# A change to a kernel

A Trainium2 kernel in raw Bass. Each change is traced through the code before it is run; then its result is given, and at the end why.

## The inputs

From the reference program:

~~~python
D_MODEL = 1024
BATCH = 1
SEQ = 512
DEPTH = 2
HEAD_DIM = 64
A_HEADS = 8
A_KV_HEADS = 2
B_GROUPS = ((128, 1), (512, 4), (2048, 16))
B_HEADS_PER_GROUP = 4
B_HEADS = len(B_GROUPS) * B_HEADS_PER_GROUP
GRID_W = 64
ROPE_THETA = 10000.0
Q_BLOCK = 128
N_EXPERTS = 16
N_GROUPS = 4
EXPERTS_PER_GROUP = N_EXPERTS // N_GROUPS
TOP_K = 2
D_EXPERT = 256
LN_EPS = 1e-5
RMS_EPS = 1e-6
DN_ALPHA = (2.0 * DEPTH) ** 0.25
DN_BETA = (8.0 * DEPTH) ** -0.25
A_Q = A_HEADS * HEAD_DIM
A_KV = A_KV_HEADS * HEAD_DIM
B_W = B_HEADS * HEAD_DIM
B_OUT = B_HEADS_PER_GROUP * HEAD_DIM
N_IN = A_Q + 2 * A_KV + 3 * B_W + 2 * D_MODEL
IN_SPLITS = (A_Q, A_Q + A_KV, A_Q + 2 * A_KV, A_Q + 2 * A_KV + B_W,
             A_Q + 2 * A_KV + 2 * B_W, A_Q + 2 * A_KV + 3 * B_W)
EPS = 1e-6
D_FF = 4 * D_MODEL
N_EVEN = (DEPTH + 1) // 2
N_ODD = DEPTH // 2
CHUNK = 128
BLOCK_Q = 128
REL_BUCKETS = 32
REL_MAX_DIST = 128
N_BIAS_HEADS = 8
SSD_D_INNER = D_MODEL
SSD_HEAD_DIM = 64
SSD_GROUPS = 4
def setup_inputs(seed=0):
    out = dict(first_inputs(seed))
    for name, value in second_inputs(seed + 1).items():
        if name != "x":
            out[name + "_2"] = value
    return out
def setup_inputs(seed=0):
    import zlib
    import numpy as np
    out = dict(_drawn_inputs(seed))
    spreads = {}
    factors = {'b_ada': 3.191,
     'q_norm_g': 8.0,
     'k_norm_g': 21.918,
     'router_bias': 2.669,
     'e_conv_b_2': 5.899,
     'e_D_2': 16.072,
     'o_sinks_2': 8.0}
    for name, (base, spread) in spreads.items():
        noise = np.random.default_rng([zlib.crc32(name.encode()), seed]).standard_normal(out[name].shape)
        drawn = base * np.exp(spread * noise) if base else spread * noise
        out[name] = jnp.asarray(drawn.astype(out[name].dtype))
    for name, factor in factors.items():
        out[name] = (out[name] * factor).astype(out[name].dtype)
    return out
~~~

## The kernel

This version passes the check below. Parts that the changes do not touch are left out, as marked.

~~~python
import itertools
import math
from contextlib import ExitStack, contextmanager
import numpy as np
import concourse.bass as bass
from concourse import mybir
F32 = mybir.dt.float32
F32R = mybir.dt.float32r
ALU = mybir.AluOpType
ACT = mybir.ActivationFunctionType
AX = mybir.AxisListType.X
P = 128
S = 512
NT = S // P
D = 1024
# ... lines 16 to 32 left out
SSD_HEADS, SSD_GROUPS, SSD_STATE = 16, 4, 128
# ... lines 34 to 37 left out
def fresh(name):
    return f"{name}_{next(_serial)}"
# ... lines 40 to 47 left out
def stage(nc, names):
    nc.reset_free_semaphores(sorted(nc.free_semaphores))
    with ExitStack() as c:
        sems = [c.enter_context(nc.semaphore(fresh(n))) for n in names.split()]
        with nc.Block() as block:
            yield (block, *sems)
        nums = sorted(s.num for s in sems)
        assert nums == list(range(nums[0], nums[-1] + 1))
        nc.multi_engine_barrier(nc.engines, sems_to_clear=range(nums[0], nums[-1] + 1))
def bcast(ap, axis, n):
    u = ap.unsqueeze(axis)
    return u.to_broadcast([n if i == axis else d for i, d in enumerate(u.shape)])
def chain(pe, out, lhs, rhs, ks, first=True, last=True):
    for i, k in enumerate(ks):
        mm = pe.matmul(out, lhs(k), rhs(k), start=first and i == 0, stop=last and i == len(ks) - 1)
# ... lines 63 to 70 left out
def warm_up(k, pe, bank, n=12):
    for _ in range(n):
        pe.matmul(k.ps[:, bank, 0:P], k.ident[:], k.ident[:], start=True, stop=True)
class Weights:
    NAMES = "half0_landed half1_landed high_done low_done half_read"
# ... lines 76 to 172 left out
        self.nc, self.A, self.K = nc, A, K
        sb = lambda n, s: c.enter_context(nc.sbuf_tensor(fresh(n), s, F32))
# ... lines 175 to 180 left out
        self.ps = c.enter_context(nc.psum_tensor("ps", [P, 8, 512], F32))
        self.sums = nc.dram_tensor("mod_sums", [2, P, 32 * P], F32, kind="Internal").ap()
# ... lines 183 to 198 left out
        raw = lambda i, a, b: self.ring[:, i, 0:a * b].rearrange("p (k n) -> p k n", k=a)
# ... lines 200 to 202 left out
def split_products(pe, W, u, i, outs, weight, other, ks, weight_left, first=True, last=True):
# ... lines 204 to 212 left out
def feature_unit(k, pe, W, hT, u, b, before=None):
    for i in range(2):
        if before is not None:
            before(i)
        wv = [W.part(a, i, KD, 256) for a in range(2)]
        split_products(pe, W, u, i, [k.ps[:, 4 * b + 2 * i + m, :] for m in range(2)], lambda a, m, q: wv[a][:, q, m * P:(m + 1) * P],
                       lambda a, m, q: hT[a][:, q, :], range(KD), True).then_inc(W.read, 1)
def token_unit(k, pe, W, hT, u, b, n, kt=KD, before=None):
# ... lines 221 to 227 left out
def start_up(k, x_source, w, b):
    nc, A = k.nc, k.A
    with ExitStack() as c:
        craw = c.enter_context(nc.sbuf_tensor(fresh("craw"), [P, 2, KD], F32))
        slots = c.enter_context(nc.sbuf_tensor(fresh("first_slots"), [P, 4, KD, 512], F32))
        acc = c.enter_context(nc.sbuf_tensor(fresh("first_acc"), [P, 4, 512], F32))
        H = 8
# ... lines 235 to 297 left out
class SideColumns:
    NAMES = "cols0_landed cols1_landed cols_sum cols_step"
    COUNT = 12
    def __init__(self, k, c, sems, which, width):
        self.k, self.which, self.width = k, which, width
        self.landed, (self.sum, self.step) = sems[0:2], sems[2:4]
        self.slots = c.enter_context(k.nc.sbuf_tensor(fresh("cols_slots"), [P, 2, KD, width], F32))
        self.acc = c.enter_context(k.nc.sbuf_tensor(fresh("cols_acc"), [P, self.COUNT * width], F32))
# ... lines 306 to 311 left out
        V, slot, acc, cond = self.k.nc.vector, self.slots[:, i], self.acc[:, bass.ds(at, self.width)], self.k.cond[:, self.which, :]
# ... lines 313 to 319 left out
    NAMES = ("row_landed rows_made row_out tile_done y_out half_sq y_sum y_root x_added x_sq x_root in_made turned high_out low_out "
             "gate_out hand_step")
    def __init__(self, k, c, sems, y, out, xn, junk, sums=None, gains=None, rows=None, whole=False, late_rows=None):
        sb = lambda name, s: c.enter_context(k.nc.sbuf_tensor(fresh(name), s, F32))
        self.k, self.y, self.out, self.xn, self.junk, self.sums, self.gains, self.whole = k, y, out, xn, junk, sums, gains, whole
# ... lines 325 to 334 left out
        ps = self.k.ps
# ... lines 336 to 359 left out
        for r, bank in zip((4, 5), self.gate_banks()):
# ... lines 361 to 418 left out
        V, y, x = self.k.nc.vector, self.y[:, t, :], self.k.x[:, t, :]
# ... lines 420 to 424 left out
        V, xn = self.k.nc.vector, self.xn[:, t % 2, :]
# ... lines 426 to 513 left out
    link = Link(dve, hand.step)
    link.n = hand.started
# ... lines 516 to 556 left out
    NAMES = "start_done gated sq_made ms_made rooted y_made turned high_out low_out head_step"
    def __init__(self, k, c, sems, src, out, nh, before=None, after=None, column=None, row=None, squares=None):
        sb = lambda name, s: c.enter_context(k.nc.sbuf_tensor(fresh(name), s, F32))
        self.k, self.src, self.out, self.nh, self.before, self.after, self.column, self.row = k, src, out, nh, before, after, column, row
# ... lines 561 to 564 left out
        self.link = None
# ... lines 566 to 570 left out
        self.link = Link(dve, self.step)
# ... lines 572 to 591 left out
    def scaled(self, dve, t):
        V, y, m = self.k.nc.vector, self.src[:, t, :], self.ms[:, t, :]
        dve.wait_ge(self.rooted, t + 1)
        self.link(V.reciprocal(m, m))
        if self.row is not None:
            V.scalar_tensor_tensor(y, y, m, self.row, ALU.mult, ALU.mult).then_inc(self.y_made, 1)
            return
        ins = V.tensor_tensor(self.per_head(y), self.per_head(y), bcast(m, 2, D // self.nh), ALU.mult)
        if self.after is not None:
            self.link(ins)
            ins = V.tensor_tensor(y, y, self.after[:, t, :], ALU.mult)
        ins.then_inc(self.y_made, 1)
# ... lines 604 to 622 left out
        V, cols = self.k.nc.vector, slice(t * P, (t + 1) * P)
# ... lines 624 to 634 left out
        W = Weights(k, sems[0:5])
        out = pair_of(nc, c, "normedT", [P, KD, S])
        H = Heads(k, c, sems[5:15], out=out, **heads)
# ... lines 638 to 747 left out
        W = Weights(k, sems[0:5])
# ... lines 749 to 804 left out
class SidePieces:
    NAMES = "piece0_landed piece1_landed piece2_landed piece3_landed sum0_stored sum1_stored piece_used piece_step"
    WIDTH, ROWS = 512, 2
    EACH = KD // ROWS
    def __init__(self, k, c, sems, which, src, dst, slots=4):
        self.n = slots
        self.k, self.which, self.src, self.dst = k, which, src, dst
        self.landed, self.stored, (self.used, self.step) = sems[0:4], sems[4:6], sems[6:8]
        self.slots = c.enter_context(k.nc.sbuf_tensor(fresh("pieces"), [P, self.n, self.ROWS, self.WIDTH], F32))
        self.acc = c.enter_context(k.nc.sbuf_tensor(fresh("piece_sums"), [P, 2, self.WIDTH], F32))
# ... lines 815 to 824 left out
        V, (s, r) = self.k.nc.vector, divmod(j, self.EACH)
        slot, acc, cond = self.slots[:, j % self.n], self.acc[:, s % 2, :], self.k.cond[:, self.which(s), :]
# ... lines 827 to 846 left out
    NAMES = "b_landed sums_landed ones_done b_done sum_done mod_done"
    def __init__(self, k, c, sems, sums, b, n, out, plus_one, gains, acc=None, banks=(6, 7)):
        sb = lambda n_, s: c.enter_context(k.nc.sbuf_tensor(fresh(n_), s, F32))
        self.k, self.sums, self.b, self.n, self.out, self.plus_one, self.gains = k, sums, b, n, out, plus_one, gains
        self.b_landed, self.landed, self.ones_done, self.b_done, self.sum_done, self.mod_done = sems
        self.acc = sb("sums", [P, n, P]) if acc is None else acc
        self.raw, self.ones, self.bcol = sb("braw", [n + 16, P]), sb("ones_m", [P, 1]), sb("bcol", [P, n + 16])
# ... lines 854 to 878 left out
        V, k, n, nr, bcol, out = self.k.nc.vector, self.k, self.n, self.nr, self.bcol, self.out
# ... lines 880 to 889 left out
    NAMES = "router_landed w_split"
    def __init__(self, k, c):
        sb = lambda n, s, t=F32: c.enter_context(k.nc.sbuf_tensor(fresh(n), s, t))
        self.k = k
        self.wr, self.wp = sb("wr", [P, KD, N_EXP]), pair_of(k.nc, c, "wr", [P, KD, N_EXP])
        self.rb, self.before = sb("rb", [P, N_EXP]), sb("before_sb", [P, 4, 4])
        self.steps, self.first_of, self.tri = sb("steps", [P, STEPS]), sb("first_of", [P, N_EXP, N_EXP]), sb("tri_sb", [P, P])
# ... lines 897 to 907 left out
        V = self.k.nc.vector
# ... lines 909 to 916 left out
def norm_to_hT(k, out, rms, eps, scale, shift, affine=None, store=None, src=None, mod=None, router=None, ahead=None, reload=None):
# ... lines 918 to 922 left out
        sb = lambda n, s: c.enter_context(nc.sbuf_tensor(fresh(n), s, F32))
        xn = k.ring[:].rearrange("p b n -> p (b n)").rearrange("p (t d) -> p t d", t=NT)
        ex, st, mv = sb("less_high", [P, 4, S]), sb("stats", [P, NT, 2, 6]), sb("mv", [P, NT, 2])
# ... lines 926 to 1108 left out
        sb = lambda n, s: c.enter_context(nc.sbuf_tensor(fresh(n), s, F32))
# ... lines 1110 to 1113 left out
        cs = sb("cs", [P, 2, NT, 32])
# ... lines 1115 to 1118 left out
        W = Weights(k, sems[0:5])
# ... lines 1120 to 1267 left out
    back = k.scratch[0:S * 256]
# ... lines 1269 to 1284 left out
def attention(k, units, loads=(), space=None, late=(), ahead=None):
    nc = k.nc
    with ExitStack() as c:
        sb = lambda n, s: c.enter_context(nc.sbuf_tensor(fresh(n), s, F32))
        idle = k.ring[:].rearrange("p b n -> p (b n)").rearrange("p (a n) -> p a n", a=8) if space is None else space
        pr, sc, pT = idle[:, 0:4], idle[:, 4:6], idle[:, 6:8]
        bank = (0, 1, 6, 7)
# ... lines 1292 to 1295 left out
        block, s_ready, max_done, exp_done, t_ready, t_out, o_ready, o_out, step, moved = c.enter_context(
            stage(nc, "s_ready max_done exp_done t_ready t_out o_ready o_out step moved"))
        N = len(units)
        n_moved = 16 * sum(len(pairs) for pairs in loads)
        first_bias = next((i for i, u in enumerate(units) if u.get("bias") is not None), N)
        W = lambda u: units[u]["k"].shape[-1]
# ... lines 1302 to 1400 left out
def branches(k, w_in, wa, wb, wo, hT, T, tail_of, sums, b, g1, g2, w_side):
# ... lines 1402 to 1406 left out
    with ExitStack() as c:
# ... lines 1408 to 1411 left out
        ones = sb("ones_b", [P, P])
        M, f, t1 = sb("Mx", [P, 16]), sb("fg", [P, 3, 16]), sb("t1c", [P, 16])
# ... lines 1414 to 1642 left out
def moe(k, l, hT, wg, wu, wd, grow, router):
    nc = k.nc
    G = N_EXP // EPG
    U = BlockUnits()
    with ExitStack() as c:
        sb = lambda n, s, t=F32: c.enter_context(nc.sbuf_tensor(fresh(n), s, t))
        rb, before, first_of, tri = router.rb, router.before, router.first_of, router.tri
        more_rows, overflow, first_row, to_overflow = (router.steps[:, a:b] for a, b in ((0, 3), (3, 10), (10, 26), (26, 42)))
        ones, ident_r = sb("ones_r", [P, P]), sb("ident_r", [P, P], F32R)
# ... lines 1652 to 1670 left out
        raw = lambda s: raw_sep[:, U.slot(s), :] if U.slot(s) < 2 else k.ring[:, U.slot(s) - 2, :]
# ... lines 1672 to 1981 left out
def first_layer(k, l, last_store):
    nc, A = k.nc, k.A
    kp = lambda ap: ap.rearrange("l (k p) n -> l p k n", p=P)[l]
    sums, next_sums = k.sums[0], k.sums[1]
    WIDE = SidePieces.WIDTH
    with ExitStack() as c:
        sb = lambda n, s: c.enter_context(nc.sbuf_tensor(fresh(n), s, F32))
        g1, g2 = sb("g1row", [P, D]), sb("g2row", [P, D])
        with ExitStack() as m:
            hT = pair_of(nc, m, "hT", [P, KD, S])
            T = {"qa": m.enter_context(nc.sbuf_tensor(fresh("qa"), [P, NT, 512], F32))}
            with ExitStack() as q:
# ... lines 1994 to 2004 left out
                with ExitStack() as b:
                    band, cls = (b.enter_context(nc.sbuf_tensor(fresh(n), s, F32)) for n, s in (("band", [P, 3, BG, 256]), ("cls", [P, 2, BG, P])))
# ... lines 2007 to 2034 left out
def dilated_units(T, band, cls):
    units = []
    for t in range(NT):
        for h in range(BG):
            p0, u = 64 * (h % 2), T["U0"][:, t, h, :]
            units.append(dict(q=T["q0T"][p0:p0 + 64, h // 2, t * P:(t + 1) * P],
                              k=T["k0T"][p0:p0 + 64, h // 2, t * P:t * P + 256],
                              bias=band[:, 0 if t == 0 else 2 if t == NT - 1 else 1, h, :],
                              v=[T["v0"][:, t + j, h * HD:(h + 1) * HD] for j in range(2)],
                              out=u[:, 0:HD], l=u[:, HD:HD + 1], m=u[:, HD + 1:HD + 2]))
            for g in range(2):
                u = T[f"U{g + 1}"][:, t, h, :]
                i = 2 * g + h // 2
                units.append(dict(q=T["qcT"][p0:p0 + 64, i, t * P:(t + 1) * P], k=T["kcT"][p0:p0 + 64, i, t * P:(t + 1) * P],
                                  bias=cls[:, g, h, :], v=[T["vc"][:, t, (4 * g + h) * HD:(4 * g + h + 1) * HD]],
# ... lines 2050 to 2056 left out
def project(k, w, hT, plan, loads=(), side_of=None, slots=3, ahead=None):
    nc = k.nc
    N = len(plan)
    with ExitStack() as c:
# ... lines 2061 to 2129 left out
        def _(dve):
            dve.nop().then_inc(W.low, 2)
            def move_out(u):
                _c, n, major, f, dst = plan[u]
                if f == "silu" or major == "few":
                    if u:
                        dve.wait_ge(free_dve, u)
                    dve.nop().then_inc(free_dve, 1)
# ... lines 2138 to 2142 left out
                last.then_inc(free_dve, 1)
# ... lines 2144 to 2152 left out
            dve.wait_ge(free_dve, N)
def conv_projection(k, w, hT, xbc, z, T, side_of, ahead):
    nc, A = k.nc, k.A
    plan = [(3072, SSD_HEADS, "few")] + [(1024 + 512 * s, 512, "xbc") for s in range(4)] + [(512 * s, 512, "z") for s in range(2)]
    U = len(plan)
    until = (2, 4, 6, 8, 10, 11, 12)
# ... lines 2159 to 2167 stand in the diff
        tile = lambda u, m: 4 * (u - 1) + m
        @block.sync
        def _(sp):
            def weights(u, i):
                c0, n, kind = plan[u]
                if kind == "xbc":
                    W.load(sp, u, i, [(W.raw(i, KD, 256), w[:, :, c0 + 256 * i:c0 + 256 * (i + 1)])])
                else:
                    W.load(sp, u, i, [(W.raw(i, KD // 2, n), w[:, 4 * i:4 * i + 4, c0:c0 + n])])
# ... lines 2177 to 2182 stand in the diff
                side.load(sp, j)
            for u in range(U):
                if 1 <= u < U - 1:
                    weights(u + 1, 0)
                    weights(u + 1, 1)
                for j in pieces[u]:
# ... lines 2189 to 2194 stand in the diff
            def small_ones(i):
                if i == 0:
                    return
                pe.wait_ge(free_act, 1)
                for t in range(NT):
# ... lines 2200 to 2205 stand in the diff
                        mm = pe.transpose(k.ps[:, bank + q - q0, t * P:(t + 1) * P], xbc[:, q, 3 + t * P:3 + (t + 1) * P], k.ident[:])
                    mm.then_inc(t_done, 1)
            def first_tiles(i):
                if i:
                    pe.wait_ge(free_act, 5)
                    pe.wait_ge(free_dve, 4)
                    pe.wait_ge(silu_done, 4)
                    token_major(0, 0)
            def second_tiles(i):
                if i:
                    pe.wait_ge(free_act, 6)
                    pe.wait_ge(silu_done, 8)
                    token_major(4, 4)
            W.start_read(pe)
            for i in range(2):
                wv = [W.part(a, i, KD // 2, SSD_HEADS) for a in range(2)]
                split_products(pe, W, 0, i, [k.ps[0:SSD_HEADS, 0, :]], lambda a, m, q: wv[a][:, q - 4 * i, :],
                               lambda a, m, q: hT[a][:, q, :], range(4 * i, 4 * i + 4), True, first=i == 0, last=i == 1).then_inc(W.read, 1)
            feature_unit(k, pe, W, hT, 1, 1, before=small_ones)
            pe.wait_ge(dt_out, 1)
            pe.wait_ge(taps_out, 2)
            feature_unit(k, pe, W, hT, 2, 0)
# ... lines 2228 to 2234 stand in the diff
            pe.wait_ge(t_out, 4)
            token_unit(k, pe, W, hT, 6, 0, 512, before=second_tiles)
            pe.wait_ge(t_out, 8)
            pe.wait_ge(silu_done, 12)
            token_major(4, 8)
        @block.scalar
        def _(act):
            def tap(q):
                if q >= 3:
                    act.wait_ge(silu_done, q - 2)
                nc.scalar.activation(cv[:, q % 3, :], xbc[:, q, 0:S], ACT.Identity, scale=taps[:, q:q + 1], bias=taps[:, 64 + q:65 + q]).then_inc(first_tap, 1)
            def silu(q):
                act.wait_ge(conv_done, q + 1)
                nc.scalar.activation(xbc[:, q, 3:3 + S], cv[:, q % 3, :], ACT.Silu).then_inc(silu_done, 1)
            def token_major(bank, q0):
                for q in range(q0, q0 + 4):
                    act.wait_ge(t_done, q + 1)
                    dst = T["xh"][:, :, q * P:(q + 1) * P] if q < 8 else T["Bt"][:, :, q - 8, :]
                    nc.scalar.copy(dst, k.ps[:, bank + q - q0, :].rearrange("p (t n) -> p t n", t=NT)).then_inc(t_out, 1)
            def move_out(u):
# ... lines 2255 to 2264 left out
                last.then_inc(free_act, 1)
            W.split_high(act, 0, 0, 16, words(0))
            W.split_high(act, 0, 1, 16, words(0))
            for u in range(1, U + 1):
                conv = 1 <= u - 2 <= 4
                if u < U:
                    W.split_high(act, u, 0, 16 * u + 16)
# ... lines 2272 to 2281 stand in the diff
                    act.wait_ge(free_dve, u - 2)
                    for m in range(3):
                        tap(tile(u - 2, m))
# ... lines 2285 to 2289 left out
                if conv:
                    tap(tile(u - 2, 3))
                    for m in (2, 3):
# ... lines 2293 to 2298 stand in the diff
        @block.vector
        def _(dve):
            link = Link(dve, step)
# ... lines 2302 to 2307 stand in the diff
                    last = V.tensor_copy(xbc[:, tile(u, m), 3:3 + S], k.ps[:, 4 * (u % 2) + m, :])
                last.then_inc(free_dve, 1)
            def convolve(q):
                dve.wait_ge(first_tap, q + 1)
                o = cv[:, q % 3, :]
                for j in (1, 2):
                    link(V.scalar_tensor_tensor(o, xbc[:, q, j:j + S], taps[:, 16 * j + q:16 * j + q + 1], o, ALU.mult, ALU.add))
                V.scalar_tensor_tensor(o, xbc[:, q, 3:3 + S], taps[:, 48 + q:49 + q], o, ALU.mult, ALU.add).then_inc(conv_done, 1)
            for u in range(U):
# ... lines 2317 to 2325 left out
                        convolve(tile(u - 2, m))
                for j in pieces[u]:
                    side.work(dve, j)
# ... lines 2329 to 2334 stand in the diff
        hid = pair_of(nc, c, "hid", [P, KD, S])
        ex = c.enter_context(nc.sbuf_tensor(fresh("hid_exact"), [P, 4, S], F32))
        block, *sems, free_dve, hid_done, stored, step = c.enter_context(
            stage(nc, f"{Weights.NAMES} {Handover.NAMES}" + (f" {SideColumns.NAMES}" if side_of is not None else "") + " free_dve hid_done stored step"))
        W = Weights(k, sems[0:5])
# ... lines 2340 to 2344 left out
        hand = Handover(k, c, sems[5:22], y, hT if side is not None else None, xn, junk, side.acc[:] if side is not None else None, gains)
# ... lines 2346 to 2388 left out
        def _(pe):
            pe.nop().then_inc(W.read, 2)
            with pe.Fori(0, C - 1) as ch:
                for j in range(4):
# ... lines 2393 to 2395 left out
                    else:
                        token_unit(k, pe, W, hid, 4 * ch + j, j % 2, 512,
                                   before=(lambda i: pe.wait_ge(hid_done, 8 * ch + 4 * i + 4)) if j == 2 else None)
# ... lines 2399 to 2416 left out
        def _(dve):
# ... lines 2418 to 2437 left out
            with dve.Fori(0, C - 1) as ch:
# ... lines 2439 to 2443 left out
                for b in range(2):
# ... lines 2445 to 2450 left out
                    dve.nop().then_inc(free_dve, 1)
# ... lines 2452 to 2455 left out
            for t in range(NT):
                yv = y[:, t, 0:512]
                V.tensor_tensor(yv, yv, k.ps[:, t, :], ALU.add).then_inc(hand.y_out, 1)
            hand_over_on_vector(k, dve, hand)
def bias_loads(k, bias, a):
    out = []
    for h in range(8):
        at = BIAS_AT + h * P * BIAS_W + P - 1
        out.append((bias[:, h, :], k.scratch[at:at + P * (BIAS_W - 1)].rearrange("(p n) -> p n", n=BIAS_W - 1)[:, a:512]))
# ... lines 2465 to 2635 stand in the diff
        sb = lambda n, s: c.enter_context(nc.sbuf_tensor(fresh(n), s, F32))
        lr = sb("lr", [P, 4, 64])
# ... lines 2638 to 2640 left out
        idle = sb("attention_space", [P, 2, 4, 512])
        sc, pr = idle[:, :, 0:2, :], idle[:, :, 2:4, :]
        pT = sb("dpT", [P, 2, 512])
        mx, nm, ls = sb("dmx", [P, 2, 2]), sb("dnm", [P, 2, 2]), sb("dls", [P, 2, 2])
        block, in_landed, ld_done, ld_exp, s_ready, max_done, exp_done, p_ready, t_ready, t_out, o_ready, o_out, step = c.enter_context(
# ... lines 2646 to 2650 left out
        def _(sp):
            sp.dma_start(lr[:], bcast(lam, 0, P)).then_inc(in_landed, 16)
            sp.wait_ge(in_landed, 16)
# ... lines 2654 to 2684 left out
        def _(act):
            act.wait_ge(ld_done, 1)
            nc.scalar.activation(ld[:], ld[:], ACT.Exp).then_inc(ld_exp, 1)
            for i in range(N + 2):
                if i < N:
# ... lines 2690 to 2692 left out
                    for m in range(2):
                        last = nc.scalar.activation(pr[:, i % 2, m, 0:W(i)], sc[:, i % 2, m, 0:W(i)], ACT.Exp,
                                                    bias=nm[:, i % 2, m:m + 1], accum_out=ls[:, i % 2, m:m + 1])
# ... lines 2696 to 2743 left out
def even_mixer(k, h, hT, y, side_of, mod, next_weights):
# ... lines 2745 to 2747 left out
    with ExitStack() as m:
# ... lines 2749 to 2751 left out
        with ExitStack() as c:
# ... lines 2753 to 2757 left out
            bias = sb("bias", [P, 8, 512])
            column = (dn[:], A["e_diff_norm_2"][0].rearrange("(p one) -> p one", one=1))
            wd = wo[:, KD:2 * KD, :]
            project(k, w, hT, plan, loads=bias_loads(k, bias, 0) + [column], side_of=side_of(0, 3), slots=2, ahead=k.ahead_n)
            diff_attention(k, qT, kT, v, bias, A["e_lambda_2"][0], lam_init, yd, dn[:], k.first_halves(wd, 0), k.next_ahead())
        norm_projection(k, wd, y, True, dict(src=yd, nh=8, column=dn[:, 0:1]), k.ahead_n, k.first_halves(w, 3072, SSD_HEADS))
    with ExitStack() as c:
        sb = lambda n, s: c.enter_context(nc.sbuf_tensor(fresh(n), s, F32))
        T = {"xh": sb("xh", [P, NT, D]), "dt": sb("dt", [P, NT, SSD_HEADS])}
        z = sb("z", [P, NT, D])
        with ExitStack() as d:
# ... lines 2769 to 2774 stand in the diff
        hT = pair_of(nc, h, "hT", [P, KD, S], side="right")
        xh, zz = (ap[:].rearrange("p t d -> p (t d)") for ap in (T["xh"], z))
        def hand_of(c, sems):
            pairs = lambda ap: ap.rearrange("p (a d) -> p a d", a=2)
            return Handover(k, c, sems, y, hT, pairs(xh[:, 0:2 * D]), pairs(zz[:, 3 * D:4 * D]), zz[:, 0:3 * D], pairs(xh[:, 2 * D:4 * D]), late_rows=0), mod
        norm_projection(k, wo[:, 0:KD, :], y, False, dict(src=T["xh"], nh=1, before=z, row=A["e_ssd_norm_2"][0]), k.ahead_n, next_weights, hand_of)
    return hT
def retention(k, T, y, next_ahead, ahead):
    nc = k.nc
    H = RET_HEADS
    with ExitStack() as c:
# ... lines 2786 to 2788 left out
        state = sb("rstate", [P, H, RET_V])
        block, in_landed, front, s_done, back, y_out, st_done, step = c.enter_context(
# ... lines 2791 to 2848 left out
def retention_projection(k, w, hT, T, sqT, skv, kT, sw, sink, side_of, ahead):
# ... lines 2850 to 2856 left out
    with ExitStack() as c:
        sb = lambda n, s: c.enter_context(nc.sbuf_tensor(fresh(n), s, F32))
        cs, ta, tb = sb("cs2", [P, 2, NT, 64]), sb("turn_a", [P, H, 64]), sb("turn_b", [P, H, 64])
# ... lines 2860 to 2902 left out
        def _(pe):
# ... lines 2904 to 2908 left out
            def rotated(u, kind, bank, count):
                def before(i):
# ... lines 2911 to 3015 left out
def odd_mixer(k, h, hT, y, side_of, mod, next_weights):
# ... lines 3017 to 3019 left out
    with ExitStack() as m:
# ... lines 3021 to 3023 left out
        with ExitStack() as c:
            sc = lambda n, s: c.enter_context(nc.sbuf_tensor(fresh(n), s, F32))
# ... lines 3026 to 3034 left out
        with ExitStack() as c:
            sc = lambda n, s: c.enter_context(nc.sbuf_tensor(fresh(n), s, F32))
# ... lines 3037 to 3039 left out
            for a_head in range(8):
                p0, g = 64 * (a_head % 2), a_head // 4
                for t in range(NT):
                    a = max(0, t - 1)
                    units.append(dict(q=sqT[p0:p0 + 64, a_head // 2, t * P:(t + 1) * P], k=kT[p0:p0 + 64, g, a * P:(t + 1) * P],
                                      bias=sw[:, a_head, 0 if t else P:256], sink=sink[:, a_head:a_head + 1],
                                      v=[skv[:, j, P + HD * g:P + HD * (g + 1)] for j in range(a, t + 1)],
                                      out=so[:, t, a_head * HD:(a_head + 1) * HD]))
            sums, raw, gains = sc("mod_sums", [P, 3 * D]), sc("braw", [6, 512]), sc("gains", [P, 2, D])
# ... lines 3049 to 3122 left out
~~~

## The check

Each version is built for the chip and then run in the instruction-level simulator with its race detector on. The run must end, and the outputs must be finite and agree with the reference within bounds. A version can fail by a data race, a semaphore race, a deadlock, NaN or inf, wrong values, a read of memory that it has not written, or a refusal by the build. The simulator fills memory that was never written with NaN and refuses most reads of bytes that still belong to an earlier tile.

## Change 1, to the kernel above

~~~diff
--- before.py
+++ after.py
@@ -2159,9 +2159,15 @@
     pieces = [range(a, b) for a, b in zip((0,) + until, until)]
     with ExitStack() as c:
         sb = lambda n, s: c.enter_context(nc.sbuf_tensor(fresh(n), s, F32))
-        raw, taps, cv = z[0:80, 1, 0:P], sb("cw", [P, 80]), sb("cv", [P, 3, S])
-        block, *sems, free_act, free_dve, in_landed, small_t, dt_out, taps_out, first_tap, conv_done, silu_done, t_done, t_out, step = c.enter_context(
-            stage(nc, f"{Weights.NAMES} {SidePieces.NAMES} free_act free_dve in_landed small_t dt_out taps_out first_tap conv_done silu_done t_done t_out step"))
+        raw, taps, cv = z[0:80, 1, 0:P], sb("cw", [P, 80]), T["xh"][:, 0:3, S:2 * S]
+        H = SSD_HEADS
+        par, tri, ones, dt = T["par"], T["tri"], sb("ones", [P, P]), T["dt"]
+        log_decay, nacs, eacs, dte, etot = (T[n] for n in ("log_decay", "nacs", "eacs", "dte", "etot"))
+        e, zs, z2, acc, cs = (sb(n, [P, NT, H]) for n in ("e_sp", "z_sp", "z2_sp", "acc_sp", "cs_ss"))
+        (block, *sems, free_act, free_dve, in_landed, par_landed, small_t, dt_out, taps_out, first_tap, conv_done, silu_done, t_done, t_out,
+         ones_done, dt_in, exp1, a_done, sums, sums_out, exp2, step) = c.enter_context(
+            stage(nc, f"{Weights.NAMES} {SidePieces.NAMES} free_act free_dve in_landed par_landed small_t dt_out taps_out first_tap conv_done silu_done "
+                      "t_done t_out ones_done dt_in exp1 a_done sums sums_out exp2 step"))
         W = Weights(k, sems[0:5])
         side = SidePieces(k, c, sems[5:], lambda s: 1, *side_of[1:], slots=2)
         words = lambda u: KD // 2 * plan[u][1]
@@ -2177,6 +2183,9 @@
             W.came_ahead(sp, ahead)
             sp.dma_start(raw[0:64, :], A["e_conv_w_2"].rearrange("e j (q p) -> (e j q) p", p=P)).then_inc(in_landed, 16)
             sp.dma_start(raw[64:80, :], A["e_conv_b_2"].rearrange("e (q p) -> (e q) p", p=P)).then_inc(in_landed, 16)
+            for i, n in enumerate(("e_dt_bias_2", "e_A_log_2", "e_D_2")):
+                sp.dma_start(par[:, i, :], bcast(A[n][0], 0, P)).then_inc(par_landed, 16)
+            sp.dma_start(tri[:], k.K["causal"]).then_inc(par_landed, 16)
             weights(1, 0)
             weights(1, 1)
             for j in range(side.n):
@@ -2189,6 +2198,7 @@
                     if j + side.n < 12:
                         side.load(sp, j + side.n)
             sp.wait_ge(in_landed, 32)
+            sp.wait_ge(par_landed, 64)
             side.end(sp, 3)
         @block.tensor
         def _(pe):
@@ -2200,6 +2210,17 @@
                     pe.transpose(k.ps[:, 1, t * SSD_HEADS:(t + 1) * SSD_HEADS], T["dtT"][:, t * P:(t + 1) * P], k.ident[0:SSD_HEADS, 0:SSD_HEADS])
                 pe.wait_ge(in_landed, 32)
                 pe.transpose(k.ps[:, 2, 0:80], raw[:], k.ident[0:80, 0:80]).then_inc(small_t, 1)
+            def running_sums(i):
+                if i == 0:
+                    return
+                pe.wait_ge(free_act, 3)
+                pe.wait_ge(free_dve, 2)
+                pe.wait_ge(ones_done, 1)
+                pe.wait_ge(a_done, 1)
+                for ch in range(NT):
+                    pe.matmul(k.ps[:, 0, ch * H:(ch + 1) * H], tri[:, 0, :], log_decay[:, ch, :], start=True, stop=True)
+                    mm = pe.matmul(k.ps[:, 1, ch * H:(ch + 1) * H], ones[:], log_decay[:, ch, :], start=True, stop=True)
+                mm.then_inc(sums, 1)
             def token_major(bank, q0):
                 for q in range(q0, q0 + 4):
                     for t in range(NT):
@@ -2228,7 +2249,9 @@
             for u in (3, 4):
                 pe.wait_ge(free_act, u - 1)
                 pe.wait_ge(free_dve, u - 2)
-                feature_unit(k, pe, W, hT, u, u % 2)
+                if u == 4:
+                    pe.wait_ge(sums_out, 1)
+                feature_unit(k, pe, W, hT, u, u % 2, before=running_sums if u == 3 else None)
             pe.wait_ge(free_act, 4)
             pe.wait_ge(free_dve, 3)
             token_unit(k, pe, W, hT, 5, 1, 512, before=first_tiles)
@@ -2272,10 +2295,20 @@
                 if u == 6:
                     token_major(0, 0)
                 if u == 7:
+                    act.wait_ge(silu_done, 16)
                     token_major(4, 4)
                 if u == 2:
                     act.wait_ge(small_t, 1)
-                    nc.scalar.copy(T["dt"][:], k.ps[:, 1, 0:NT * SSD_HEADS].rearrange("p (t h) -> p t h", t=NT)).then_inc(dt_out, 1)
+                    nc.scalar.copy(dt[:], k.ps[:, 1, 0:NT * SSD_HEADS].rearrange("p (t h) -> p t h", t=NT)).then_inc(dt_out, 1)
+                    act.wait_ge(par_landed, 64)
+                    nc.scalar.activation(par[:, 1, :], par[:, 1, :], ACT.Exp).then_inc(exp1, 1)
+                    act.wait_ge(dt_in, 1)
+                    nc.scalar.activation(e[:], e[:], ACT.Exp, scale=-1.0).then_inc(exp1, 1)
+                if u == 5:
+                    act.wait_ge(sums_out, 1)
+                    nc.scalar.activation(eacs[:], eacs[:], ACT.Exp)
+                    nc.scalar.activation(dte[:], dte[:], ACT.Exp)
+                    nc.scalar.activation(etot[:], etot[:], ACT.Exp).then_inc(exp2, 1)
                 if conv:
                     act.wait_ge(taps_out, 2)
                     act.wait_ge(free_act, u - 1)
@@ -2293,6 +2326,7 @@
                         silu(tile(u - 2, m))
             token_major(4, 8)
             act.wait_ge(dt_out, 1)
+            act.wait_ge(exp2, 1)
             act.wait_ge(free_act, U)
             act.wait_ge(silu_done, 16)
             act.wait_ge(t_out, 12)
@@ -2302,6 +2336,34 @@
             V = nc.vector
             dve.nop().then_inc(W.low, 2)
             V.memset(xbc[:, :, 0:3], 0.0).then_inc(taps_out, 1)
+            V.memset(ones[:], 1.0).then_inc(ones_done, 1)
+            def step_sizes():
+                dve.wait_ge(dt_out, 1)
+                dve.wait_ge(par_landed, 64)
+                link(V.tensor_tensor(dt[:], dt[:], bcast(par[:, 0, :], 1, NT), ALU.add))
+                V.scalar_tensor_tensor(e[:], dt[:], -1.0, dt[:], ALU.mult, ALU.max).then_inc(dt_in, 1)
+            def decays():
+                dve.wait_ge(exp1, 2)
+                link(V.tensor_scalar(zs[:], e[:], 2.0, None, ALU.add))
+                link(V.reciprocal(zs[:], zs[:]))
+                link(V.tensor_tensor(zs[:], zs[:], e[:], ALU.mult))
+                link(V.tensor_tensor(z2[:], zs[:], zs[:], ALU.mult))
+                link(V.tensor_scalar(acc[:], z2[:], 1.0 / 19, None, ALU.mult))
+                for n in range(8, 0, -1):
+                    link(V.scalar_tensor_tensor(acc[:], acc[:], 1.0 / (2 * n + 1), z2[:], ALU.add, ALU.mult))
+                link(V.scalar_tensor_tensor(acc[:], acc[:], 1.0, zs[:], ALU.add, ALU.mult))
+                link(V.tensor_scalar(dt[:], dt[:], 0.0, None, ALU.max))
+                link(V.scalar_tensor_tensor(dt[:], acc[:], 2.0, dt[:], ALU.mult, ALU.add))
+                link(V.tensor_tensor(log_decay[:], dt[:], bcast(par[:, 1, :], 1, NT), ALU.mult))
+                V.tensor_scalar(log_decay[:], log_decay[:], -1.0, None, ALU.mult).then_inc(a_done, 1)
+            def sums_to_factors():
+                dve.wait_ge(sums, 1)
+                acs, tot = (k.ps[:, b, 0:NT * H].rearrange("p (t h) -> p t h", t=NT) for b in (0, 1))
+                link(V.tensor_copy(cs[:], acs))
+                link(V.tensor_copy(etot[:], tot))
+                V.tensor_scalar(nacs[:], cs[:], -1.0, None, ALU.mult)
+                V.tensor_copy(eacs[:], cs[:])
+                V.tensor_tensor(dte[:], etot[:], cs[:], ALU.subtract).then_inc(sums_out, 1)
             def move_out(u):
                 W.done(dve, u, 1)
                 for m in (2, 3):
@@ -2329,6 +2391,11 @@
                 if u == 1:
                     dve.wait_ge(small_t, 1)
                     V.tensor_copy(taps[:], k.ps[:, 2, 0:80]).then_inc(taps_out, 1)
+                    step_sizes()
+                if u == 2:
+                    decays()
+                if u == 3:
+                    sums_to_factors()
 def mlp(k, w1, w2, hT, y, ahead, side_of=None, mod=None, next_ahead=None, store=None):
     nc = k.nc
     with ExitStack() as c:
@@ -2465,171 +2532,145 @@
     return out
 def ssd(k, xbc, T, next_ahead, ahead):
     nc = k.nc
-    A = k.A
     H, G, R = SSD_HEADS, SSD_GROUPS, SSD_HEADS // SSD_GROUPS
     with ExitStack() as c:
         sb = lambda n, s: c.enter_context(nc.sbuf_tensor(fresh(n), s, F32))
-        par = sb("par", [P, 3, H])
-        tri = sb("tri", [P, 2, P])
-        ones = sb("ones", [P, P])
-        dt = T["dt"]
-        e, z, z2, acc = (sb(n, [P, NT, H]) for n in ("e_sp", "z_sp", "z2_sp", "acc_sp"))
-        a, nacs, eacs, dte, etot, cs = (sb(n, [P, NT, H]) for n in ("a_ss", "nacs", "eacs", "dte", "etot", "cs_ss"))
-        X = sb("Xdt", [P, NT, H, 64])
-        Xd = sb("Xdec", [P, 2, R * 64])
+        par, tri, X, dt = T["par"], T["tri"], sb("Xdt", [P, NT, D]), T["dt"]
+        log_decay, nacs, eacs, dte, etot = (T[n] for n in ("log_decay", "nacs", "eacs", "dte", "etot"))
+        Xd = sb("Xdec", [P, 3, R * 64])
         idle = sb("ssd_space", [P, 4 * D])
-        seg, M = (idle[:, i * 2 * R * P:(i + 1) * 2 * R * P].rearrange("p (b r n) -> p b r n", b=2, r=R) for i in range(2))
+        seg, M = (idle[:, i * 3 * R * P:(i + 1) * 3 * R * P].rearrange("p (b r n) -> p b r n", b=3, r=R) for i in range(2))
         state = sb("state", [P, G, R * 64])
         yt = sb("yt", [P, 2, R * 64])
-        (block, in_landed, dt_in, exp1, a_done, sums, sums_out, exp2, front, seg_done, dec_done, m_done, back, y_out,
-         xd_done, st_done, x_used, skip_done, step) = c.enter_context(stage(
-            nc, "in_landed dt_in exp1 a_done sums sums_out exp2 front seg_done dec_done m_done back y_out xd_done st_done x_used skip_done step"))
+        (block, front, seg_done, dec_done, m_done, back, y_out, x_made, xd_done, aged, st_done, skip_done, step) = c.enter_context(stage(
+            nc, "front seg_done dec_done m_done back y_out x_made xd_done aged st_done skip_done step"))
         units = [(ch, g) for ch in range(NT) for g in range(G)]
         N = len(units)
         BT = lambda ch, g: xbc[:, 8 + g, 3 + ch * P:3 + (ch + 1) * P]
         CT = lambda ch, g: xbc[:, 12 + g, 3 + ch * P:3 + (ch + 1) * P]
+        cb = lambda i: k.ps[:, i % 2, 0:P]
         xh = T["xh"][:].rearrange("p t (h d) -> p t h d", d=64)
+        Xh = X[:].rearrange("p t (h d) -> p t h d", d=64)
+        by_head = lambda ap: ap.rearrange("p (r d) -> p r d", r=R)
         @block.sync
         def _(sp):
-            for i, n in enumerate(("e_dt_bias_2", "e_A_log_2", "e_D_2")):
-                sp.dma_start(par[:, i, :], bcast(A[n][0], 0, P)).then_inc(in_landed, 16)
-            sp.dma_start(tri[:], k.K["causal"]).then_inc(in_landed, 16)
-            sp.wait_ge(in_landed, 64)
             k.load_ahead(sp, next_ahead)
         @block.gpsimd
         def _(pool):
-            pool.wait_ge(in_landed, 64)
-            for ch in range(NT):
-                pool.wait_ge(x_used, ch + 1)
-                nc.gpsimd.tensor_tensor(xh[:, ch], xh[:, ch], bcast(par[:, 2, :], 2, 64), ALU.mult).then_inc(skip_done, 1)
+            V = nc.gpsimd
+            def decayed(i):
+                ch, g = units[i]
+                hs = slice(g * R, (g + 1) * R)
+                pool.wait_ge(x_made, ch + 1)
+                if i >= 3:
+                    pool.wait_ge(back, i - 2)
+                V.tensor_tensor(by_head(Xd[:, i % 3, :]), Xh[:, ch, hs], bcast(dte[:, ch, hs], 2, 64), ALU.mult).then_inc(xd_done, 1)
+            def skip(ch):
+                V.tensor_tensor(xh[:, ch], xh[:, ch], bcast(par[:, 2, :], 2, 64), ALU.mult).then_inc(skip_done, 1)
+            def scaled(ch):
+                V.tensor_tensor(Xh[:, ch], xh[:, ch], bcast(dt[:, ch, :], 2, 64), ALU.mult).then_inc(x_made, 1)
+            pool.wait_ge(x_made, 1)
+            decayed(0)
+            skip(0)
+            decayed(1)
+            decayed(2)
+            scaled(1)
+            for v in range(N):
+                ch, g = units[v]
+                if ch:
+                    pool.wait_ge(back, v + 1)
+                    pool.wait_ge(st_done, v - G + 1)
+                    st = by_head(state[:, g, :])
+                    V.tensor_tensor(st, st, bcast(etot[:, ch, g * R:(g + 1) * R], 2, 64), ALU.mult).then_inc(aged, 1)
+                if v + 3 < N:
+                    decayed(v + 3)
+                if g == 1 and ch + 1 < NT:
+                    pool.wait_ge(x_made, ch + 2)
+                    skip(ch + 1)
+                if g == 2 and ch + 2 < NT:
+                    scaled(ch + 2)
             pool.wait_ge(skip_done, NT)
         @block.scalar
         def _(act):
-            act.wait_ge(in_landed, 64)
-            nc.scalar.activation(par[:, 1, :], par[:, 1, :], ACT.Exp).then_inc(exp1, 1)
-            act.wait_ge(dt_in, 1)
-            nc.scalar.activation(e[:], e[:], ACT.Exp, scale=-1.0).then_inc(exp1, 1)
-            act.wait_ge(sums_out, 1)
-            nc.scalar.activation(eacs[:], eacs[:], ACT.Exp)
-            nc.scalar.activation(dte[:], dte[:], ACT.Exp)
-            nc.scalar.activation(etot[:], etot[:], ACT.Exp).then_inc(exp2, 1)
             for i, (ch, g) in enumerate(units):
                 act.wait_ge(seg_done, i + 1)
                 for r in range(R):
                     h = g * R + r
-                    last = nc.scalar.activation(seg[:, i % 2, r, :], seg[:, i % 2, r, :], ACT.Exp, bias=nacs[:, ch, h:h + 1])
+                    last = nc.scalar.activation(seg[:, i % 3, r, :], seg[:, i % 3, r, :], ACT.Exp, bias=nacs[:, ch, h:h + 1])
                 last.then_inc(dec_done, 1)
                 if i == N // 2:
                     round_ahead(k, act, ahead)
             act.wait_ge(dec_done, N)
         @block.tensor
         def _(pe):
-            pe.wait_ge(a_done, 1)
-            for ch in range(NT):
-                pe.matmul(k.ps[:, 0, ch * H:(ch + 1) * H], tri[:, 0, :], a[:, ch, :], start=True, stop=True)
-                mm = pe.matmul(k.ps[:, 1, ch * H:(ch + 1) * H], ones[:], a[:, ch, :], start=True, stop=True)
-            mm.then_inc(sums, 1)
-            pe.wait_ge(sums_out, 1)
-            warm_up(k, pe, 7, 26)
-            for v in range(-1, N):
-                if v + 1 < N:
-                    i = v + 1
+            for v in range(-2, N):
+                if v + 2 < N:
+                    i = v + 2
                     ch, g = units[i]
                     if i >= 2:
+                        pe.wait_ge(seg_done, i - 1)
                         pe.wait_ge(m_done, i - 1)
-                    pe.matmul(k.ps[:, i % 2, 0:P], BT(ch, g), CT(ch, g), start=True, stop=True)
+                    pe.matmul(cb(i), BT(ch, g), CT(ch, g), start=True, stop=True)
                     for r in range(R):
                         h = g * R + r
-                        mm = pe.matmul(k.ps[:, 2 + i % 2, r * P:(r + 1) * P], a[:, ch, h:h + 1].to_broadcast([P, P]), tri[:, 0, :],
+                        mm = pe.matmul(k.ps[:, 2 + i % 2, r * P:(r + 1) * P], log_decay[:, ch, h:h + 1].to_broadcast([P, P]), tri[:, 0, :],
                                        start=True, stop=True)
                     mm.then_inc(front, 1)
                 if v >= 0:
                     ch, g = units[v]
                     pe.wait_ge(m_done, v + 1)
+                    pe.wait_ge(x_made, ch + 1)
                     pe.wait_ge(xd_done, v + 1)
                     if v >= 2:
                         pe.wait_ge(y_out, v - 1)
                     if v >= G:
                         pe.wait_ge(st_done, v - G + 1)
                     for r in range(R):
-                        pe.matmul(k.ps[:, 4 + v % 2, r * 64:(r + 1) * 64], M[:, v % 2, r, :], X[:, ch, g * R + r, :], start=True, stop=True)
+                        pe.matmul(k.ps[:, 4 + v % 2, r * 64:(r + 1) * 64], M[:, v % 3, r, :], Xh[:, ch, g * R + r, :], start=True, stop=True)
                     if ch:
                         pe.matmul(k.ps[:, 4 + v % 2, 256:512], CT(ch, g), state[:, g, :], start=True, stop=True)
-                    pe.matmul(k.ps[:, 6 + v % 2, 0:256], T["Bt"][:, ch, g, :], Xd[:, v % 2, :], start=True, stop=True).then_inc(back, 1)
+                    pe.matmul(k.ps[:, 6 + v % 2, 0:256], T["Bt"][:, ch, g, :], Xd[:, v % 3, :], start=True, stop=True).then_inc(back, 1)
         @block.vector
         def _(dve):
             link = Link(dve, step)
             V = nc.vector
-            link(V.memset(ones[:], 1.0))
-            dve.wait_ge(in_landed, 64)
-            link(V.tensor_tensor(dt[:], dt[:], bcast(par[:, 0, :], 1, NT), ALU.add))
-            link(V.scalar_tensor_tensor(e[:], dt[:], -1.0, dt[:], ALU.mult, ALU.max))
-            dve.nop().then_inc(dt_in, 1)
-            dve.wait_ge(exp1, 2)
-            link(V.tensor_scalar(z[:], e[:], 2.0, None, ALU.add))
-            link(V.reciprocal(z[:], z[:]))
-            link(V.tensor_tensor(z[:], z[:], e[:], ALU.mult))
-            link(V.tensor_tensor(z2[:], z[:], z[:], ALU.mult))
-            link(V.tensor_scalar(acc[:], z2[:], 1.0 / 19, None, ALU.mult))
-            for n in range(8, 0, -1):
-                link(V.scalar_tensor_tensor(acc[:], acc[:], 1.0 / (2 * n + 1), z2[:], ALU.add, ALU.mult))
-            link(V.scalar_tensor_tensor(acc[:], acc[:], 1.0, z[:], ALU.add, ALU.mult))
-            link(V.tensor_scalar(dt[:], dt[:], 0.0, None, ALU.max))
-            link(V.scalar_tensor_tensor(dt[:], acc[:], 2.0, dt[:], ALU.mult, ALU.add))
-            link(V.tensor_tensor(a[:], dt[:], bcast(par[:, 1, :], 1, NT), ALU.mult))
-            V.tensor_scalar(a[:], a[:], -1.0, None, ALU.mult).then_inc(a_done, 1)
-            for ch in range(NT):
-                V.tensor_tensor(X[:, ch], xh[:, ch], bcast(dt[:, ch, :], 2, 64), ALU.mult).then_inc(x_used, 1)
-            dve.wait_ge(x_used, NT)
-            dve.wait_ge(sums, 1)
-            acs, tot = (k.ps[:, b, 0:NT * H].rearrange("p (t h) -> p t h", t=NT) for b in (0, 1))
-            link(V.tensor_copy(cs[:], acs))
-            link(V.tensor_scalar(nacs[:], cs[:], -1.0, None, ALU.mult))
-            link(V.tensor_copy(eacs[:], cs[:]))
-            link(V.tensor_copy(etot[:], tot))
-            link(V.tensor_tensor(dte[:], etot[:], cs[:], ALU.subtract))
-            dve.nop().then_inc(sums_out, 1)
-            dve.wait_ge(exp2, 1)
-            for j in range(-1, N + 1):
-                if j + 1 < N:
-                    i = j + 1
-                    ch, g = units[i]
-                    hs = slice(g * R, (g + 1) * R)
-                    dve.wait_ge(front, i + 1)
-                    if i >= 2:
-                        dve.wait_ge(m_done, i - 1)
-                    V.tensor_tensor(seg[:, i % 2], k.ps[:, 2 + i % 2, :].rearrange("p (r l) -> p r l", r=R), bcast(tri[:, 1, :], 1, R),
-                                    ALU.add).then_inc(seg_done, 1)
+            V.tensor_tensor(Xh[:, 0], xh[:, 0], bcast(dt[:, 0, :], 2, 64), ALU.mult).then_inc(x_made, 1)
+            for j in range(-2, N + 1):
                 if 0 <= j < N:
                     dve.wait_ge(dec_done, j + 1)
-                    if j >= 2:
-                        dve.wait_ge(back, j - 1)
-                    V.tensor_tensor(M[:, j % 2], seg[:, j % 2], bcast(k.ps[:, j % 2, 0:P], 1, R), ALU.mult).then_inc(m_done, 1)
-                if j + 1 < N:
-                    if i >= 2:
-                        dve.wait_ge(back, i - 1)
-                    V.tensor_tensor(Xd[:, i % 2, :].rearrange("p (r d) -> p r d", r=R), X[:, ch, hs], bcast(dte[:, ch, hs], 2, 64),
-                                    ALU.mult).then_inc(xd_done, 1)
+                    if j >= 3:
+                        dve.wait_ge(back, j - 2)
+                    V.tensor_tensor(M[:, j % 3], seg[:, j % 3], bcast(cb(j), 1, R), ALU.mult).then_inc(m_done, 1)
                 if j >= 1:
                     v = j - 1
                     ch, g = units[v]
                     hs = slice(g * R, (g + 1) * R)
                     dve.wait_ge(back, v + 1)
                     dve.wait_ge(skip_done, ch + 1)
-                    y = yt[:, v % 2, :].rearrange("p (r d) -> p r d", r=R)
-                    diag = k.ps[:, 4 + v % 2, 0:256].rearrange("p (r d) -> p r d", r=R)
+                    y = by_head(yt[:, v % 2, :])
+                    diag = by_head(k.ps[:, 4 + v % 2, 0:256])
+                    if ch:
+                        off = by_head(k.ps[:, 4 + v % 2, 256:512])
+                        V.tensor_tensor(y, off, bcast(eacs[:, ch, hs], 2, 64), ALU.mult).then_inc(step, 1)
+                        link.n += 1
                     link(V.tensor_tensor(xh[:, ch, hs], xh[:, ch, hs], diag, ALU.add))
                     if ch:
-                        off = k.ps[:, 4 + v % 2, 256:512].rearrange("p (r d) -> p r d", r=R)
-                        link(V.tensor_tensor(y, off, bcast(eacs[:, ch, hs], 2, 64), ALU.mult))
-                        link(V.tensor_tensor(xh[:, ch, hs], xh[:, ch, hs], y, ALU.add))
-                        st = state[:, g, :].rearrange("p (r d) -> p r d", r=R)
-                        link(V.tensor_tensor(st, st, bcast(etot[:, ch, hs], 2, 64), ALU.mult))
+                        V.tensor_tensor(xh[:, ch, hs], xh[:, ch, hs], y, ALU.add).then_inc(step, 1)
+                        link.n += 1
+                        dve.wait_ge(aged, v - G + 1)
                         V.tensor_tensor(state[:, g, :], state[:, g, :], k.ps[:, 6 + v % 2, 0:256], ALU.add).then_inc(st_done, 1)
                     else:
                         V.tensor_copy(state[:, g, :], k.ps[:, 6 + v % 2, 0:256]).then_inc(st_done, 1)
                     dve.wait_ge(st_done, v + 1)
+                    dve.wait_ge(step, link.n)
                     dve.nop().then_inc(y_out, 1)
+                if j + 2 < N:
+                    i = j + 2
+                    dve.wait_ge(front, i + 1)
+                    if i >= 3:
+                        dve.wait_ge(m_done, i - 2)
+                    V.tensor_tensor(seg[:, i % 3], k.ps[:, 2 + i % 2, :].rearrange("p (r l) -> p r l", r=R), bcast(tri[:, 1, :], 1, R),
+                                    ALU.add).then_inc(seg_done, 1)
 def diff_attention(k, qT, kT, v, bias, lam, lam_init, y, dn, next_ahead, ahead):
     nc = k.nc
     with ExitStack() as c:
@@ -2769,6 +2810,9 @@
             xbc = d.enter_context(nc.sbuf_tensor(fresh("xbcT"), [P, 16, S + 3], F32))
             T["dtT"] = z[0:SSD_HEADS, 0, 0:S]
             T["Bt"] = d.enter_context(nc.sbuf_tensor(fresh("B_tok"), [P, NT, SSD_GROUPS, P], F32))
+            sd = lambda n, s: d.enter_context(nc.sbuf_tensor(fresh(n), s, F32))
+            T.update({n: sd(n, [P, NT, SSD_HEADS]) for n in ("log_decay", "nacs", "eacs", "dte", "etot")})
+            T.update(par=sd("par", [P, 3, SSD_HEADS]), tri=sd("tri", [P, 2, P]))
             conv_projection(k, w, hT, xbc, z, T, side_of(3, 3), k.next_ahead())
             h.close()
             ssd(k, xbc, T, k.first_halves(wo, 0), k.next_ahead())
~~~

### Trace

1. Hunks in order.
- `conv_projection` head: `cv` becomes `T["xh"][:, 0:3, S:2 * S]`; new tiles `ones`, `e`, `zs`, `z2`, `acc`, `cs`; eight new semaphores.
- SP loads `par` and `tri` on `par_landed`, and waits for 64.
- PE gains `running_sums` (banks 0, 1) inside unit 3, and a `sums_out` wait before unit 4.
- ScalarE gains a `silu_done` 16 wait at u = 7, Exp of `par[:, 1, :]` and `e` at u = 2, Exp of `eacs`, `dte`, `etot` at u = 5, and a final `exp2` wait.
- VectorE gains `step_sizes`, `decays`, `sums_to_factors` at u = 1, 2, 3.
- `ssd`: preamble removed; `seg`, `M`, `Xd` have three slots; `Xd`, most of `X` and the state decay move to GpSimd; PE runs two units ahead.
- `even_mixer` allocates the shared tiles.

2. `cv` inside `xh`. It covers columns 512 to 1023 of rows 0 to 2. `token_major(0, 0)` writes columns 0 to 511, disjoint. `token_major(4, 4)` writes columns 512 to 1023 after `act.wait_ge(silu_done, 16)`. Are all sixteen silu issued before it? `conv` holds for u = 3 to 6, so yes. Each silu waited for `conv_done`, so VectorE has finished with `cv` too. Closed.

3. DMA semaphore. Four DMAs give 64 and every direct waiter asks for 64. PE reads `tri` after `a_done`, which follows `dve.wait_ge(par_landed, 64)`.

4. Softplus chain. `dt_out` and `par_landed` precede the linked add to `dt`; `dt_in` precedes the Exp of `e`; `exp1` reaches 2 before `decays`. Inside `decays` every step is linked and the last one carries `a_done`. Could this cycle? ScalarE at u = 2 needs VectorE's u = 1 tail, which needs `dt_out`, issued just before. `decays` at u = 2 needs only ScalarE's u = 2 block. No cycle appears in the printed lines; lines 2272 and 2317 to 2325 are left out.

5. Banks 0 and 1 in `running_sums`. Unit 2 uses b = 0, banks 0 to 3; unit 3 uses banks 4 to 7. `free_act` 3 counts units 0, 1, 2 and `free_dve` 2 counts units 1, 2, the same counts that the loop uses at u = 4 for these banks. ScalarE's move-out of unit 2 comes at its u = 3 and needs only unit 2 and the first half of unit 3 at most. Unit 4 overwrites banks 0 to 3 after `sums_out` 1, which follows the two linked PSUM copies. The sixteen-column groups are single matmuls with `start=True`; the Trainium skill, PSUM — Partial Sum Buffer, says this clears bits and not data, so earlier columns survive.

6. `sums_to_factors`. The writes of `nacs` and `eacs` carry no increment; `sums_out` rides on the later `dte` write in VectorE's FIFO queue. ScalarE reads all after `sums_out`. The three unlinked instructions read `cs` and `etot`, both linked, and write distinct tiles. This rests on a later VectorE increment covering earlier VectorE writes, the pattern of `last.then_inc(free_dve, 1)`; the queue is strict FIFO, so it is taken as closed with small doubt.

7. Space. `seg` is `idle[:, 0:1536]`, `M` is `idle[:, 1536:3072]`, inside 4096. `Xd` grows 1 KiB, `cv` frees 6 KiB. No full sum is made here.

8. GpSimd prologue and `x_made`. VectorE gives the first increment. GpSimd waits for 1, then issues `decayed(0)`, `skip(0)`, `decayed(1)`, `decayed(2)`, `scaled(1)`. All increments after the first come from GpSimd and follow that wait, so each value has one source. `skip(0)` overwrites `xh[:, 0]` after VectorE's read. `scaled(1)` reads `xh[:, 1]`; `skip(1)` at v = 1 follows `pool.wait_ge(x_made, 2)`. `scaled(2)` is at v = 2, `scaled(3)` at v = 6; `decayed(8)` at v = 5 waits 3, `decayed(12)` at v = 9 waits 4. All are issued earlier. Operands are SBUF only, which is legal for GpSimd.

9. `Xd` slots. `decayed(3)` writes slot 0 after `back` 1, the read by unit 0; `decayed(15)` waits `back` 13, unit 12, slot 0. Correct.

10. State decay. At v = 4: `back` 5 (PE has read `state[:, 0]`), `st_done` 1 (unit 0's copy), then `aged` 1. VectorE waits `aged` v − 3 = 1 before the add. At v = 15: `back` 16, `st_done` 12, `aged` 12. PE at v waits `st_done` v − 3. The values match the old order: read, scale, add. For `back` 5, PE needs `xd_done` 5, from `decayed(4)` at GpSimd's v = 1; no cycle.

11. PE against VectorE. PE at v issues front i = v + 2 after `seg_done` and `m_done` reach v + 1. VectorE at j = v gives `m_done` v + 1 first, and later waits `front` j + 3, which is unit j + 2, now issuable. At j = −2, −1 fronts 1 and 2 need no wait. `back` j for v = j − 1 needs `m_done` j, `y_out` j − 2, both earlier. `cb(i)` bank i % 2 is rewritten after `m_done` i − 1, banks 2, 3 after `seg_done` i − 1. `seg` slot i % 3 waits `m_done` i − 2; `M` slot j % 3 waits `back` j − 2. These close, and no deadlock forms.

12. The output lines on VectorE. For ch ≥ 1: A writes `y` and increments `step`, `link.n += 1`; B is `link(...)` on `xh`; C reads `xh` and `y`. The body of `Link` is left out; its use with `link.n` and `dve.wait_ge(step, link.n)` fits increment, count, wait. At v = 4, `link.n` is 4 from units 0 to 3; A makes 5, B makes 6 and the wait asks for 6, met only when both finish. C makes 7, and `dve.wait_ge(step, 7)` precedes the `y_out` nop. All increments come from one engine in order. `yt` slot v % 2 was last read by C of v − 2, awaited there. The nop is no completion signal, as the PSUM page warns, but `st_done` v + 1 and `step` cover every read of banks 4 to 7 before it.

13. `xh` sharing. VectorE touches `xh[:, ch]` after `skip_done` ch + 1; `skip(1)` at GpSimd's v = 1 needs only `back` 2 from `decayed(4)`. `skip(2)` at v = 5 follows `aged` 2, which needs `back` 6 and `st_done` 2, both reachable before VectorE's v = 8.

14. Removed waits. `in_landed`, `exp2`, `a_done`, `sums_out` are replaced by the stage barrier; ScalarE's final `exp2` wait covers its Exp writes. `dt`, `log_decay`, `par`, `tri` are written under the same names in `conv_projection`. `warm_up` carried no wait. ScalarE's in-place Exp on `seg` waits `seg_done` i + 1, which itself follows the prior use of the slot.

15. Weighing. No fault was followed to a failure. The riskiest new access is GpSimd's in-place scale of `state[:, g, :]`, closed by `pool.wait_ge(back, v + 1)`, `pool.wait_ge(st_done, v - G + 1)` and `dve.wait_ge(aged, v - G + 1)`. Residual doubt lies in step 6, in unprinted lines of `conv_projection` and in semaphore or SBUF limits. The forecast is that the version passes.

Verdict before the run: it passes the check (chance of passing: 70 in 100).

### Result

The version passed the check. It also gave the right result on a Trainium2 chip.

## Why change 1 passed

A near version failed with a data race:

~~~text
PsumBankConflict: PSUM bank conflict (core 0): DVE READ(ps) and the earlier PE WRITE(ps) both use PSUM bank 0, partitions 0-31, and nothing orders them: the earlier instruction is PE instruction #8220 and engine DVE is only synchronized with PE instructions through #8219.
Prior Instruction I-13309 :  PE Matmult out=[dt.float32@ps_set+256:[[4096, 128], [1, 128]]] in=[dt.float32@xbcT_398_set+7213:[[8240, 128], [1, 128]], dt.float32@xbcT_398_set+5153:[[8240, 128], [1, 128]]] start_tensor_calc=True stop_tensor_calc=True tile_size=(128, 128) tile_position=(0, 0) 
[cut]
~~~

From that version to this one (the hunks that bear on the fault; 2 others are left out):

~~~diff
--- before.py
+++ after.py
@@ -2549,5 +2549,5 @@
         BT = lambda ch, g: xbc[:, 8 + g, 3 + ch * P:3 + (ch + 1) * P]
         CT = lambda ch, g: xbc[:, 12 + g, 3 + ch * P:3 + (ch + 1) * P]
-        cb = lambda i: k.ps[:, 0, (i % 4) * P:(i % 4 + 1) * P]
+        cb = lambda i: k.ps[:, i % 2, 0:P]
         xh = T["xh"][:].rearrange("p t (h d) -> p t h d", d=64)
         Xh = X[:].rearrange("p t (h d) -> p t h d", d=64)
@@ -2608,12 +2608,11 @@
                     i = v + 2
                     ch, g = units[i]
-                    if i >= 3:
-                        pe.wait_ge(seg_done, i - 2)
-                    if i >= 4:
-                        pe.wait_ge(m_done, i - 3)
+                    if i >= 2:
+                        pe.wait_ge(seg_done, i - 1)
+                        pe.wait_ge(m_done, i - 1)
                     pe.matmul(cb(i), BT(ch, g), CT(ch, g), start=True, stop=True)
                     for r in range(R):
                         h = g * R + r
-                        mm = pe.matmul(k.ps[:, 1 + i % 3, r * P:(r + 1) * P], log_decay[:, ch, h:h + 1].to_broadcast([P, P]), tri[:, 0, :],
+                        mm = pe.matmul(k.ps[:, 2 + i % 2, r * P:(r + 1) * P], log_decay[:, ch, h:h + 1].to_broadcast([P, P]), tri[:, 0, :],
                                        start=True, stop=True)
                     mm.then_inc(front, 1)
~~~

The riskiest place is PSUM in `ssd`, where TensorE now runs two units ahead of VectorE. The deciding rule is from the Trainium skill, PSUM — Partial Sum Buffer: two engines must be kept apart per bank and quadrant, even at different columns.

The near version had `cb = lambda i: k.ps[:, 0, (i % 4) * P:(i % 4 + 1) * P]`, four slots in bank 0, guarded by address only (`m_done` at `i - 3`, for `i >= 4`). The message names a write at `ps_set+256`, slot 2. Its inputs 7213 = 14·515 + 3 and 5153 = 10·515 + 3 are `CT` and `BT` of ch 0, g 2, so unit 2. PE issued it with no wait. The VectorE read is likely `bcast(cb(0), 1, R)`, ordered only through `front` 2, the end of unit 1.

Here `cb = lambda i: k.ps[:, i % 2, 0:P]` alternates banks. `pe.wait_ge(m_done, i - 1)` holds unit i until VectorE has read unit i − 2 from that bank. For i = 2, `m_done` 1 follows the read of bank 0, and unit 1 sits in bank 1. `pe.wait_ge(seg_done, i - 1)` does the same for banks 2 and 3. The chip run gave the right result.

The trace in hindsight. Step 11 decided it: "`cb(i)` bank i % 2 is rewritten after `m_done` i − 1, banks 2, 3 after `seg_done` i − 1", though it named another access as riskiest.

Step 4 is false in listing line 2272 as left out: lines 2272 to 2281 stand in the diff, and the left-out ScalarE lines are 2255 to 2264 and 2285 to 2289.

Steps 2, 4 and 5 rested on left-out lines of `conv_projection`; step 12 guessed the body of `Link`. The run settles these, the space question of step 7, and, for the race detector, the unlinked `nacs` and `eacs` writes of step 6.

To carry over. When a change deepens how far TensorE runs ahead of a PSUM reader, list per bank, not per column slot, which matmul can be in flight during each VectorE read. Check that a wait which implies that read is done, directly or through another engine, or a barrier such as the stage barrier, precedes every further write to that bank.
